# A change to a kernel

A Trainium2 kernel in Tile. Each change is traced through the code before it is run; then its result is given, and at the end why.

## The inputs

From the reference program:

~~~python
D_MODEL = 1024
BATCH = 1
SEQ = 256
DEPTH = 1
N_HEADS = 8
QK_NOPE_DIM = 64
QK_ROPE_DIM = 32
V_HEAD_DIM = 64
Q_LORA_RANK = 384
KV_LORA_RANK = 256
ROPE_BASE = 10000.0
Q_BLOCK = 128
QK_DIM = QK_NOPE_DIM + QK_ROPE_DIM
ATTN_WIDTH = N_HEADS * V_HEAD_DIM
CONV_CHANNELS = 512
CONV_KERNEL = 31
N_GROUPS = 4
EXPERTS_PER_GROUP = 8
TOP_K_IN_GROUP = 2
D_EXPERT = 128
EPS = 1e-6
SPLIT_POINTS = tuple(int(v) for v in np.cumsum([Q_LORA_RANK, KV_LORA_RANK, QK_ROPE_DIM, 2 * CONV_CHANNELS]))
IN_COLS = Q_LORA_RANK + KV_LORA_RANK + QK_ROPE_DIM + 2 * CONV_CHANNELS + 2 * D_MODEL
DEPTH_2 = 2
CHUNK = 64
N_MIXERS = 2
GDN_QK_HEADS = 8
GDN_V_HEADS = 16
GDN_HEAD_DIM = 128
GDN_QK_WIDTH = GDN_QK_HEADS * GDN_HEAD_DIM
GDN_V_WIDTH = GDN_V_HEADS * GDN_HEAD_DIM
GDN_CONV_CH = 2 * GDN_QK_WIDTH + GDN_V_WIDTH
GDN_IN_WIDTH = GDN_CONV_CH + GDN_V_WIDTH + 2 * GDN_V_HEADS
CONV_WIDTH = 4
FOX_HEADS = 16
FOX_HEAD_DIM = 64
FOX_WIDTH = FOX_HEADS * FOX_HEAD_DIM
def setup_inputs(seed=0):
    out = dict(first_inputs(seed))
    for name, value in second_inputs(seed + 1).items():
        if name != "x":
            out[name + "_2"] = value
    return out
def setup_inputs(seed=0):
    import zlib
    import numpy as np
    out = dict(_drawn_inputs(seed))
    spreads = {}
    factors = {'ada_b': 3.096,
     'norm1_g': 8.0,
     'norm2_g': 5.966,
     'q_norm_g': 8.0,
     'kv_norm_g': 8.0,
     'conv_b': 8.0,
     'conv_ln_g': 8.0,
     'conv_ln_b': 8.0,
     'router_group_b': 8.0,
     'router_expert_b': 8.0,
     'final_norm_g': 2.706,
     'ada_b_2': 3.192,
     'a_norm_w_2': 3.118,
     'b_qn_w_2': 8.0,
     'b_kn_w_2': 8.0,
     'b_f_bias_2': 27.64}
    for name, (base, spread) in spreads.items():
        noise = np.random.default_rng([zlib.crc32(name.encode()), seed]).standard_normal(out[name].shape)
        drawn = base * np.exp(spread * noise) if base else spread * noise
        out[name] = __import__('jax').numpy.asarray(drawn.astype(out[name].dtype))
    for name, factor in factors.items():
        out[name] = (out[name] * factor).astype(out[name].dtype)
    return out
~~~

## The kernel

This version passes the check below. Parts that the changes do not touch are left out, as marked.

~~~python
import math
from contextlib import ExitStack
from types import SimpleNamespace
import numpy as np
import concourse.bacc as bacc
import concourse.bass as bass
import concourse.tile as tile
from concourse import mybir
from concourse.bass_utils import run_bass_kernel_spmd
F = mybir.dt.float32
R = mybir.dt.float32r
B16 = mybir.dt.bfloat16
# ... lines 13 to 130 left out
        while self.q and (j is None or j in self.q):
# ... lines 132 to 136 left out
class Kern:
    def __init__(self, tc, ctx, inp, out, taps=None):
        self.tc, self.nc, self.ctx, self.inp, self.out, self.taps = tc, tc.nc, ctx, inp, out, taps
        self.const = ctx.enter_context(tc.tile_pool(name="const", bufs=1))
        self.wp = ctx.enter_context(tc.tile_pool(name="weights", bufs=1))
        self.sm = ctx.enter_context(tc.tile_pool(name="small", bufs=2))
        self.res = ctx.enter_context(tc.tile_pool(name="resid", bufs=1))
        self.dr = ctx.enter_context(tc.tile_pool(name="rows", bufs=4, space=bass.MemoryType.DRAM))
        self.ps = ctx.enter_context(tc.tile_pool(name="psum", bufs=1, space=PSUM))
        self.NR, self.NH = 4, 4
# ... lines 147 to 154 left out
        if self.taps is None or name not in self.taps:
# ... lines 156 to 204 left out
    def vec_load(self, rows_list):
        nc = self.nc
        n = sum(r.shape[0] for r in rows_list)
        raw = self.sm.tile([n, 128], F, name="vecraw", bufs=2)
        o = 0
        for r in rows_list:
            nc.sync.dma_start(raw[o:o + r.shape[0], :], r)
            o += r.shape[0]
        return raw
    def vec_turn(self, raw, name):
        nc = self.nc
        n = raw.shape[0]
        p = self.ptp()
        nc.tensor.transpose(p[:, :n], raw, self.ident[:n, :n])
# ... lines 219 to 221 left out
    def wdma(self, w2d, k0, kn, n0, n):
        raw = self.wp.tile([128, 2048], F, name="raw", bufs=self.NR)
        v = raw[:, :kn * n].rearrange("p (k n) -> p k n", k=kn)
# ... lines 225 to 234 left out
    def wpieces(self, w2d, ka, kb, n0, n, hl=None):
# ... lines 236 to 246 left out
        def hi(pc, v, ks, i):
            if i == 0:
                kn = pc[1]
                pair = hl() if hl else [self.wp.tile([128, 2048], R, name="hl", bufs=self.NH) for _ in range(2)]
# ... lines 251 to 264 left out
    def gemm_tok_g(self, h, ko, w2d, n0, n, evac, psum=None):
# ... lines 266 to 269 left out
        def body():
            nc, pieces = self.nc, st["pc"]
            hh, hl = h
# ... lines 273 to 280 left out
            for t, (k0, kn, whi, wlo) in order:
                for k in range(kn):
                    kk = k0 + k
                    a = hh[:, kk, t * 128:(t + 1) * 128]
                    b = hl[:, kk, t * 128:(t + 1) * 128]
# ... lines 286 to 300 left out
    def gemm_wide(self, h, ko, w2d, n0, evac, n=256, step=8):
        pts = []
        def make(ka, kb):
# ... lines 304 to 307 left out
            def body():
# ... lines 309 to 311 left out
                hh, hl = h
                (k0, kn, whi, wlo), = st["pc"]
                cost = 0.0
                for t in range(2):
                    for k in range(kn):
                        kk = k0 + k
                        a = hh[:, kk, t * 128:(t + 1) * 128]
                        b = hl[:, kk, t * 128:(t + 1) * 128]
# ... lines 320 to 331 left out
    def gemm_tok_m(self, h, ko, w2d, n0, n, evac, i0, hl=None):
        st = {}
        def load():
            st["pc"], todo = self.wpieces(w2d, 0, ko, n0, n, hl)
# ... lines 336 to 352 left out
    def gemm_parts(self, h, ko, w2d, n0, evac, parts, hl=None):
        st, pts = {}, {}
        def make(i, ts, ka, kb):
            def load():
                if i:
                    return []
                st["pc"], todo = self.wpieces(w2d, 0, ko, n0, 256, hl)
# ... lines 360 to 377 left out
    def gemm_feat_g(self, h, ko, w2d, n0, n, evac):
# ... lines 379 to 382 left out
        def body():
            nc, pieces = self.nc, st["pc"]
            hh, hl = h
            cost = 0.0
            for bp in range(n // 256):
                p = self.pmm().rearrange("p (b t) -> p b t", b=2)
                for b in range(2):
                    c0 = bp * 256 + b * 128
                    for k0, kn, whi, wlo in pieces:
                        for k in range(kn):
# ... lines 393 to 395 left out
                            nc.tensor.matmul(p[:, b, :], wa, hl[:, kk, :], start=False, stop=False)
# ... lines 397 to 415 left out
    def ada_load(self, w2d, ci, tiles=None):
        wv = w2d.rearrange("(p j) n -> p j n", j=8)
        out = []
        for hf in range(2):
            if tiles:
                raw = tiles(hf) if callable(tiles) else tiles[hf]
            elif hf and self.second:
                raw = self.ring(4, "raw4", F, 2048)
            else:
                raw = self.wp.tile([128, 2048], F, name="raw", bufs=self.NR)
            v = raw.rearrange("p (j n) -> p j n", j=4)
# ... lines 427 to 460 left out
    def ada_send(self, part, r0, ci, out, hf, strided):
        nc = self.nc
        q = self.ada_q or nc.scalar
        d = self.dr.tile([4, 512], F, name="part")
        q.dma_start(d, part[0:128:32, :])
        sl = slice(64 * hf, 64 * hf + 64)
# ... lines 467 to 484 left out
    def row_put(self, cols):
# ... lines 486 to 490 left out
        d = self.dr.tile([1024], F, name="row")
# ... lines 492 to 604 left out
    def rope_tables(self, keep, pos):
# ... lines 606 to 609 left out
        for nm, src, n in (("c", pc, 2), ("r", prow, 256)):
            if n == 2:
                hi_i, lo_i = [pool.tile([128, 2], I32, name=f"p{i}") for i in "hl"]
                hi_f, lo_f = [pool.tile([128, 2], F, name=f"pf{i}") for i in "hl"]
# ... lines 614 to 683 left out
    def block1a(self):
        nc, tc, inp, feed = self.nc, self.tc, self.inp, self.feed
        const = self.const
        with tc.tile_pool(name="p1", bufs=1) as pool, tc.manual_schedule(engines=MANUAL):
# ... lines 688 to 697 left out
            x = self.res.tile([128, 2, 1024], F, name="x")
# ... lines 699 to 771 left out
    def block1_rest(self, pool, U, x, h, crep, u, ql, kvl, qss, kss, gq, gk, vraw, craw):
# ... lines 773 to 793 left out
        def spare():
            return [self.ring(2 + i, f"hl{i}", R, 2048) for i in range(2)]
# ... lines 796 to 889 left out
        feed.finish(guq[1])
        feed.side(rope(qv[:, :, :, 64:96], qv[:, :, :, 64:96], 8), 2.0)
        feed.finish(adas[0])
        feed.pops, feed.lead = 1, 2
        for i in range(8):
            last = gate(i)
            feed.add(last, adas[2 + i])
        feed.finish(ga1)
        gt1, rowd = U("gt1r", "T0", 1024), []
        feed.chain((30.0, lambda: rowd.append(self.row_put(cols["gt1"]))), (10.0, lambda: self.row_get(rowd[0], gt1)))
        self.tap("q", q)
        self.tap("k", k)
        ah = U("ah", "T1", 4, 256, dt=R)
        al = U("al", "T2", 4, 256, dt=R)
        def turned(hd, qk, p):
            nc.scalar.activation(qk, p, AF.Copy)
        def group(i, po, rs):
            of = pool.tile([128, 2, 256], F, name="of1", tag="A2", bufs=3)
            nc.vector.reciprocal(rs, rs)
            nc.vector.tensor_tensor(of.rearrange("p t (h d) -> p t h d", h=4), po,
                                    rs[:, :, :, None].to_broadcast([128, 2, 4, 64]), OP.mult)
            def turn():
                p = self.ptp().rearrange("p (k t) -> p k t", k=2)
                for b in range(2):
                    for t in range(2):
                        nc.tensor.transpose(p[:, b, t * 128:(t + 1) * 128], of[:, t, 128 * b:128 * b + 128], ident)
                sl = slice(2 * i, 2 * i + 2)
                nc.scalar.activation(ah[:, sl, :], p, AF.Copy)
                nc.vector.tensor_sub(al[:, sl, :], p, ah[:, sl, :].bitcast(F))
                done.add(i)
            feed.later(turn, 4.0)
        s2, s3 = [[o[:, i] for i in range(4)]
                  for o in [o.rearrange("p s (a n) -> p s a n", a=2)
                            for o in (self.ring(2, "pp", F, 4, 512), self.ring(3, "qk", F, 4, 512))]]
        self.attend(pool, 8, 96, lambda t, hd: (qv[:, t, hd, :], k[:, t, hd, :]), turned,
                    lambda t: (self.maskb[:, t, :], 0), 2, 96.0 ** -0.5, lambda kt, hd: v[:, kt, hd, :],
                    group, self.ATT1_STEP, slots={"P": s2[:3], "qkT": s3[:3], "PT": [s2[3], s3[3]]})
        yh = U("yh", "H0", 8, 256, dt=R)
        yl = U("yl", "H1", 8, 256, dt=R)
        uh = U("u_hi", "T4", 4, 256, dt=R)
        ul = U("u_lo", "T5", 4, 256, dt=R)
        def wo(i):
            def ev(bp, p):
                sl = slice(4 * i + 2 * bp, 4 * i + 2 * bp + 2)
                nc.vector.tensor_mul(gates[0][:, sl, :], p, gates[0][:, sl, :])
            return self.gemm_feat_g((ah, al), 4, inp["w_o_attn"][0], 512 * i, 512, ev)
        def wc(i):
            def ev(bp, p):
                s0 = 4 * i + 2 * bp
                sl = slice(s0, s0 + 2)
                t2 = pool.tile([128, 2, 256], F, name="yt", tag="A2", bufs=3)
                nc.vector.tensor_mul(t2, p, gates[1][:, sl, :])
                nc.vector.tensor_add(t2, gates[0][:, sl, :], t2)
                nc.scalar.activation(yh[:, sl, :], t2, AF.Copy)
# ... lines 944 to 949 stand in the diff
                for t in range(2):
                    yt = pool.tile([128, 256], F, name="yg", tag="A2", bufs=3)
# ... lines 952 to 957 stand in the diff
        xt, lgp = [], []
        def copy(i):
            xt[i] = (xt[i], self.sm.tile([128, 2, 256], F, name="hft", bufs=2))
            nc.vector.tensor_copy(xt[i][1], xt[i][0])
        def route(i):
            if not lgp:
                lgp.extend(self.ptp()[:, :36] for _ in range(2))
            for k in range(2):
                for t in range(2):
                    nc.tensor.matmul(lgp[t], xt[i][1][:, k, t * 128:(t + 1) * 128], self.rw[:, 2 * i + k, :],
                                     start=i + k == 0, stop=i + k == 4)
        def router():
            a2, b2 = const.tile([128, 8], F, name="a2"), cols["b2"]
            nc.vector.scalar_tensor_tensor(a2, cols["sc2"], 1.0, self.g2, op0=OP.add, op1=OP.mult)
            self.a2s = const.tile([128, 8], F, name="a2s")
            self.b2s = cols["b2s"]
            nc.vector.scalar_tensor_tensor(self.a2s, cols["sc2s"], 1.0, self.g2s, op0=OP.add, op1=OP.mult)
            p = self.ptp()[:, :36]
            for k in range(8):
                nc.tensor.matmul(p, b2[:, k:k + 1].to_broadcast([128, 128]), self.rw[:, k, :],
                                 start=k == 0, stop=k == 7)
            nc.vector.tensor_add(self.rb, p, self.rb)
            nc.vector.tensor_tensor(self.rw, self.rw, a2[:, :, None].to_broadcast([128, 8, 36]), OP.mult)
        self.mods = [self.ada2(0, 2 + j, lambda hf, j=j: self.ring(2 * j + hf, "adam", F, 2048),
                               self.crep2b if j else None) for j in range(2)]
        def load():
            self.mods[1].todo = self.mods[1].load()
            return []
        ahead = Job(load, lambda: iter(()), split=False)
        two = [wo(0), wo(1), wc(0), wc(1), self.mods[0], w2(0), w2(1), ahead, w2(2), w2(3)]
        feed.hold = two[0]
        feed.ahead, feed.lead = self.AHEAD, 0
        feed.add(*two)
        feed.exhaust(conv)
        pm = self.ptp()[:, :256]
        for b in range(4):
            nc.tensor.matmul(pm, self.ones, cv[:, b, :], start=b == 0, stop=b == 3)
        mu = U("mu", "T5", 256)
        nc.scalar.activation(mu, pm, AF.Copy, scale=1.0 / 512)
        sq = U("csq", "T3", 4, 256)
        for b in range(4):
            nc.vector.tensor_sub(cv[:, b, :], cv[:, b, :], mu)
            nc.scalar.activation(sq[:, b, :], cv[:, b, :], AF.Square)
        feed.until(lambda: feed.q[0] is two[0] and done == {0, 1})
        for i in range(2):
            nc.scalar.activation(gates[i], gates[i], AF.Sigmoid)
        feed.hold = None
        feed.run(1.2)
        pv_ = self.ptp()
        for t in range(2):
            for b in range(4):
                nc.tensor.matmul(pv_[:, t:t + 1], sq[:, b, t * 128:(t + 1) * 128], self.ones[:, 0:1],
                                 start=b == 0, stop=b == 3)
        var = pool.tile([128, 2], F, name="cvar")
# ... lines 1012 to 1045 left out
            for t in range(2):
                for a, src in enumerate(qk_of(t, hd)):
                    nc.tensor.transpose(p[:, a, t * 128:(t + 1) * 128], src, ident)
            turned(hd, qk, p)
            st[hd]["qk"] = qk
        def score(hd):
            qk = st[hd]["qk"]
            s = self.ptp().rearrange("p (t k) -> p t k", t=2)
            for t in range(2):
                m, c0 = mask(t)
                nc.tensor.matmul(s[:, t, :nks[t]], qk[:, 0, t * 128:(t + 1) * 128], qk[:, 1, :nks[t]],
                                 start=True, stop=False)
                nc.tensor.matmul(s[:, t, c0:c0 + m.shape[-1]], self.identb, m, start=False, stop=True)
            nb = self.sm.tile([128, 2], F, name="snb", bufs=6)
            P = st[hd]["P"] = slots["P"][hd % 3] if slots else pool.tile([128, 2, 256], F, name="P", bufs=3)
            if nks[0] == 256:
                nc.vector.reduce_max(nb, s, axis=AX.X)
            else:
                for t in range(2):
                    nc.vector.reduce_max(nb[:, t:t + 1], s[:, t, :nks[t]], axis=AX.X)
            nc.vector.tensor_scalar(nb, nb, -scale, None, op0=OP.mult)
            for t in range(2):
                nc.scalar.activation(P[:, t, :nks[t]], s[:, t, :nks[t]], AF.Exp, scale=scale, bias=nb[:, t:t + 1],
                                     accum_out=rs[:, hd // 4, t, hd % 4:hd % 4 + 1])
        def pturn(hd):
            P = st[hd]["P"]
            pt = self.ptp().rearrange("p (k q) -> p k q", k=2)
            for kt, t in pairs:
                nc.tensor.transpose(pt[:, kt, t * 128:(t + 1) * 128], P[:, t, kt * 128:(kt + 1) * 128], ident)
            PT = slots["PT"][hd % 2] if slots else pool.tile([128, 2, 256], F, name="PT", bufs=2)
            if full == 2:
                nc.scalar.activation(PT, pt, AF.Copy)
            else:
                nc.scalar.activation(PT[:, 0, :], pt[:, 0, :], AF.Copy)
                nc.vector.tensor_copy(PT[:, 1, 128:], pt[:, 1, 128:])
            st[hd]["PT"] = PT
        def weigh(hd):
            i, j = hd // 4, hd % 4
            if j == 0:
                st[hd]["po"] = self.ptp().rearrange("p (t h d) -> p t h d", t=2, h=4)
            po, PT = st[4 * i]["po"], st[hd]["PT"]
            for t in range(2):
                kts = range(nks[t] // 128)
                for kt in kts:
                    nc.tensor.matmul(po[:, t, j], PT[:, kt, t * 128:(t + 1) * 128], v_of(kt, hd),
                                     start=kt == 0, stop=kt == kts[-1])
            if j == 3:
                group(i, po, rs[:, i])
        self.staged(n, (turn, score, pturn, weigh), step)
    def staged(self, n, stages, us):
        m = len(stages)
        for r in range(n + m - 1):
            for j in range(m):
                if 0 <= r - j < n:
# ... lines 1100 to 1106 stand in the diff
    CONV_RATE, ATT1_STEP, LEAD = 1.7, 1.6, 800
    DQ = "0000"
    SEQ = ["k0 k1 k2 k3", "z0 z1 v0 b0 v1 b1 z2 z3 b2 v2", "v4 v5 v6 z4 v7 z5 z6 z7", "b3 v3"]
    REST, LO_ALL = 2, True
    GATES = (2, 3)
    TURN_WAIT = (2.0, 2.0, 8.0)
    READ2, FIN2, QA = 5.0, 9.0, 1
    READ, FIN, AHEAD, ROUTE = 9.0, 9.0, 5, 2.0
    def ffn1(self, pool, nt, xs, c0, gu, wslot, x="", groups=None):
        nc, b = self.nc, 1
        M = 32 * nt
        pg = self.ptp()[:, :256]
        for ss, k in [(ss, k) for ss in (groups or [range(nt)]) for k in range(8)]:
            for s in ss:
                nc.tensor.matmul(pg[32 * s:32 * s + 32, :], xs[:, k, c0 + 32 * s:c0 + 32 * s + 32],
                                 gu[s][:, :, k * 128:(k + 1) * 128], start=k == 0, stop=k == 7)
        sg = pool.tile([128, 128], F, name="esg" + x, bufs=b)
        nc.scalar.activation(sg[:M], pg[:M, 0:128], AF.Silu)
        hid = pool.tile([128, 128], F, name="ehid" + x, bufs=b)
        nc.vector.scalar_tensor_tensor(hid[:M], pg[:M, 128:256], wslot[:M], sg[:M], op0=OP.mult, op1=OP.mult)
        return hid
    def ffn_turn(self, pool, nt, hid, x=""):
        nc = self.nc
        M = 32 * nt
        pt = self.ptp()
        nc.tensor.transpose(pt[:, :M], hid[:M, :], self.ident[:M, :M])
        hT = pool.tile([128, 128], F, name="ehT" + x, bufs=1)
        nc.vector.tensor_copy(hT[:, :M], pt[:, :M])
        return hT
    def ffn2(self, pool, nt, hT, dn, x=""):
        nc = self.nc
        M = 32 * nt
        out = []
        for n in range(2):
            py = self.ptp() if n else self.pmm()
            sl = slice(n * 512, (n + 1) * 512)
            for s in range(nt):
                nc.tensor.matmul(py[32 * s:32 * s + 32, :], hT[:, 32 * s:32 * s + 32], dn[s][n],
                                 start=True, stop=True)
            yh = pool.tile([128, 512], R, name="eyh", bufs=2)
            yl = self.sm.tile([128, 512], R, name="eyl", tag="hft", bufs=2)
            ys = self.sm.tile([128, 512], F, name="eys", tag="part", bufs=1)[:M]
            nc.vector.tensor_mul(ys, py[:M], self.gt2[:M, sl])
            nc.scalar.activation(yh[:M], ys, AF.Copy)
            nc.vector.tensor_sub(yl[:M], ys, yh[:M].bitcast(F))
            out.append((yh, yl))
        return out
    def ffn3(self, nt, ys, acc, first, last, PT, ns=(0, 1)):
        nc = self.nc
        M = 32 * nt
        for n in ns:
            yh, yl = ys[n]
            for t in range(2):
                w = PT[:M, t * 128:(t + 1) * 128]
                nc.tensor.matmul(acc[t][n], w, yh[:M], start=first, stop=False)
                nc.tensor.matmul(acc[t][n], w, yl[:M], start=False, stop=last)
    def one_hots(self, pool, iota, c0, n, slot, wk, x="x", pf=None):
# ... lines 1164 to 1217 left out
    def dyn_index(self, pool, j, tag):
# ... lines 1219 to 1221 left out
        i2 = pool.tile([128, 32], F, name="dind2" + tag)
        nc.vector.scalar_tensor_tensor(i2, self.oend, float(j), ind, op0=OP.is_gt, op1=OP.mult)
        r = pool.tile([128, 2], F, name="dr" + tag)
        nc.vector.tensor_mul(ind, i2, self.eio)
        nc.vector.reduce_sum(r[:, 0:1], ind, axis=AX.X)
        nc.vector.reduce_sum(r[:, 1:2], i2, axis=AX.X)
        nc.vector.tensor_scalar(r[:, 0:1], r[:, 0:1], 128.0, self.pidf, op0=OP.mult, op1=OP.add)
        nc.vector.tensor_scalar(r[:, 1:2], r[:, 1:2], -65536.0, 65536.0, op0=OP.mult, op1=OP.add)
        idx = pool.tile([128, 1], I32, name="didx" + tag)
        nc.vector.tensor_add(idx, r[:, 0:1], r[:, 1:2])
        return idx
    def dyn_load(self, idxs, gu, dd):
        nc, inp = self.nc, self.inp
        for d in gu + [dd]:
            nc.gpsimd.memset(d, 0.0)
        gv = inp["expert_w_gate"].rearrange("l g e (p j) f -> (l g e p) (j f)", j=8)
        uv = inp["expert_w_up"].rearrange("l g e (p j) f -> (l g e p) (j f)", j=8)
        dv = inp["expert_w_down"].rearrange("l g e f d -> (l g e f) d")
        for j, idx in enumerate(idxs):
            for dst, src in ((gu[j][:, 0, :], gv), (gu[j][:, 1, :], uv), (dd[:, j, :], dv)):
                nc.gpsimd.indirect_dma_start(out=dst, out_offset=None, in_=src,
                                             in_offset=bass.IndirectOffsetOnAxis(ap=idx[:, 0:1], axis=0),
                                             bounds_check=32 * 128 - 1, oob_is_err=False)
        return gu, [[dd[:, j, 512 * n:512 * n + 512] for n in range(2)] for j in range(len(idxs))]
    def moe_consts(self):
        nc, inp, c = self.nc, self.inp, self.const
        self.g2s = c.tile([128, 8], F, name="g2s")
        nc.sync.dma_start(self.g2s, inp["norm2_g"][0].rearrange("(p j) -> p j", j=8))
        self.rw = c.tile([128, 8, 36], F, name="rw")
        nc.sync.dma_start(self.rw[:, :, 0:32], inp["router_expert_w"][0].rearrange("(k p) n -> p k n", p=128))
        nc.sync.dma_start(self.rw[:, :, 32:36], inp["router_group_w"][0].rearrange("(k p) n -> p k n", p=128))
        self.rb = c.tile([128, 36], F, name="rb")
        nc.sync.dma_start(self.rb[:, 0:32], bcast(inp["router_expert_b"][0], 128))
        nc.sync.dma_start(self.rb[:, 32:36], bcast(inp["router_group_b"][0], 128))
        eio = self.sm.tile([128, 32], F, name="eio", tag="hft", bufs=2)
        nc.gpsimd.iota(eio, pattern=[[1, 32]], base=0, channel_multiplier=0,
                       allow_small_or_imprecise_dtypes=True)
        self.n512, self.iom, self.rev = [c.tile([128, n], dt, name=nm) for nm, n, dt in
                                         (("n512", 128, B16), ("iom", 32, F), ("rev", 32, F))]
        nc.vector.tensor_scalar(self.n512, self.identb, -512.0, None, op0=OP.mult)
        nc.vector.tensor_scalar(self.iom, eio, -512.0, None, op0=OP.add)
        nc.vector.tensor_scalar(self.rev, eio, -1.0, 32.0, op0=OP.mult, op1=OP.add)
    def moe(self, x):
        nc, tc, inp, feed = self.nc, self.tc, self.inp, self.feed
        with tc.tile_pool(name="p2", bufs=1, reuse_waits="tile") as pool:
            made = {}
            def T(name, *shape, dt=F):
                if name not in made:
                    made[name] = pool.tile([128] + list(shape), dt, name=name)
                return made[name]
            gate = inp["expert_w_gate"].rearrange("l g e (p j) f -> (l g e) p (j f)", j=8)
            up = inp["expert_w_up"].rearrange("l g e (p j) f -> (l g e) p (j f)", j=8)
            down = inp["expert_w_down"].rearrange("l g e f d -> (l g e) f d")
# ... lines 1275 to 1291 stand in the diff
                elif q == 7:
                    nc.sync.dma_start(by_columns(e), down[28:32, :, 512 * (s - 4):512 * (s - 4) + 512]
                                      .rearrange("e f d -> f e d"))
                else:
                    s2 = 4 * q + 2 * (s - 4)
                    nc.sync.dma_start(e, down[s2:s2 + 2].rearrange("e f d -> f e d"))
            def by_columns(e):
                return e.rearrange("p a n -> p (a n)").rearrange("p (e n) -> p e n", e=4)
            def ahead(q):
                for i in range(6 * q, 6 * q + 6):
                    if i not in loaded:
                        eload(i)
            def spare():
                if not extra:
                    extra.extend(ering(t) for t in ("r1", "raw"))
                return extra
            def quad(q):
                ahead(q)
                e = [loaded[6 * q + s] for s in range(6)]
                if q == 7:
                    return e[:4], [[by_columns(o)[:, s] for o in e[4:]] for s in range(4)]
                return e[:4], [[e[4 + s // 2][:, s % 2, 512 * n:512 * n + 512] for n in range(2)] for s in range(4)]
            with tc.manual_schedule(engines=MOE_MANUAL):
                def own(name, *shape, dt=F, bufs=1):
                    return [pool.tile([128] + list(shape), dt, name=name, bufs=bufs) for _ in range(bufs)][0]
                self.xnp = [T(n, 2, 8, 128, dt=R) for n in ("xnh", "xnl")]
                hot = own("hot", 2, 288, dt=R)
                own("PTs", 256, dt=R, bufs=2)
                own("eyh", 512, dt=R, bufs=2)
                own("xs8", 8, 32)
                OH = T("OH", 2, 2, 32)
                T("e2", 2, 32)
                for t in ("ex0", "ex1", "ex2", "ex3"):
                    made[t] = ering(t)
                own("xs", 8, 256)
                self.gt2 = T("gt2r", 1024)
                for n in ("esg", "ehid", "ehT"):
                    own(n, 128)
                for n in ("oh1q", "oh2q", "so", "rks"):
                    T(n, 2, 32)
                tio, iota = T("tio", 256, dt=B16), T("iota", 32)
                made["ex4"] = ering("ex4")
                feed.add(self.mods[1])
                for k, i in enumerate(self.EFIRST):
                    if k == 5:
                        nc.sync.dma_start(self.gt2, bcast(self.gt2d, 128))
                    eload(i)
            iom, rev, n512 = self.iom, self.rev, self.n512
            tid = T("tid", 2)
            for o, pat, b, m in ((iota, [[1, 32]], 0, 0), (tid, [[128, 2]], 1, 1), (tio, [[1, 256]], 1, 0)):
                nc.gpsimd.iota(o, pattern=pat, base=b, channel_multiplier=m, allow_small_or_imprecise_dtypes=True)
            self.eio = iota[:, 0:32]
            xp = pool.tile([128, 2, 8, 128], F, name="xs", bufs=1)
            rows = [x[:, t].rearrange("q (p j) -> q j p", j=8) for t in range(2)]
            for t in range(2):
                nc.gpsimd.tensor_copy(xp[:, t, :, 0:96], rows[t][:, :, 0:96])
            with tc.manual_schedule(engines=MOE_MANUAL | {ET.DVE}):
                warm = T("warm", 1)
                nc.gpsimd.memset(warm, 0.0)
# ... lines 1351 to 1356 stand in the diff
                    nc.vector.scalar_tensor_tensor(lg[:, t, :], self.lgp[t], r[:, t:t + 1], self.rb,
                                                   op0=OP.mult, op1=OP.add)
                self.tap("lg", lg)
                def first_max(src, m, n, name, op=OP.is_equal, oh=None):
                    eq = T(name + "q", 2, n)
                    mr = T(name + "r", 2)
                    for t in range(2):
                        nc.vector.scalar_tensor_tensor(eq[:, t, :], src[:, t, :], m[:, t:t + 1], rev[:, 0:n],
                                                       op0=OP.is_equal, op1=OP.mult)
                    nc.vector.reduce_max(mr, eq, axis=AX.X)
                    oh = T(name, 2, n) if oh is None else oh
                    nc.vector.tensor_tensor(oh, rev[:, None, 0:n].to_broadcast([128, 2, n]),
                                            mr[:, :, None].to_broadcast([128, 2, n]), op)
                    return oh
                gl = lg[:, :, 32:36]
                gm = T("gm", 2)
                nc.vector.reduce_max(gm, gl, axis=AX.X)
                ge = T("ge", 2, 4)
                nc.vector.tensor_tensor(ge, gl, gm[:, :, None].to_broadcast([128, 2, 4]), OP.subtract)
                nc.scalar.activation(ge, ge, AF.Exp)
                nc.scalar.activation(self.crep2b, self.crep2, AF.Copy)
                for t in range(2):
                    nc.scalar.activation(self.xnp[0][:, t], xp[:, t], AF.Copy, scale=r[:, t:t + 1])
                ohg = first_max(gl, gm, 4, "ohg", OP.not_equal)
                lm4 = T("lm", 2, 4, 8)
                nc.vector.scalar_tensor_tensor(lm4, ohg[:, :, :, None].to_broadcast([128, 2, 4, 8]), NEG,
                                               lg[:, :, 0:32].rearrange("p t (g e) -> p t g e", g=4),
                                               op0=OP.mult, op1=OP.add)
                lm = lm4.rearrange("p t g e -> p t (g e)")
                m1 = T("m1", 2)
                nc.vector.reduce_max(m1, lm, axis=AX.X)
                oh1 = first_max(lm, m1, 32, "oh1", oh=OH[:, 0])
                e2 = T("e2", 2, 32)
                nc.vector.scalar_tensor_tensor(e2, oh1, NEG, lm, op0=OP.mult, op1=OP.add)
                mx2 = T("mx2", 2)
                nc.vector.reduce_max(mx2, e2, axis=AX.X)
                dd = T("dd", 2)
                nc.vector.tensor_sub(dd, mx2, m1)
                nc.scalar.activation(dd, dd, AF.Exp)
                nc.scalar.activation(warm, warm, AF.Silu)
                self.ada_q = nc.gpsimd
                feed.run(100.0)
                self.ada_q = None
                oh2 = first_max(e2, mx2, 32, "oh2", oh=OH[:, 1])
                mm = T("mm2", 2, 32, dt=B16)
                nc.vector.tensor_add(mm, oh1, oh2)
                prk = self.ptp()
                rk = prk[:, 0:64].rearrange("p (t e) -> p t e", t=2)
                cnt_ = prk[:, 64:96]
                for t in range(2):
                    nc.tensor.matmul(rk[:, t], n512, mm[:, t], start=True, stop=False)
                    if t:
                        nc.tensor.matmul(rk[:, 1], self.onesb, mm[:, 0], start=False, stop=False)
                    nc.tensor.matmul(rk[:, t], self.tribf, mm[:, t], start=False, stop=True)
# ... lines 1411 to 1416 left out
            with tc.manual_schedule(engines=MOE_MANUAL):
# ... lines 1418 to 1474 left out
                self.moe_loop(pool, x, iota, iom, rk, wk, hot, at, bw, tio, overflow, etile, quad, ahead, spare)
# ... lines 1476 to 1480 left out
    def moe_loop(self, pool, x, iota, iom, rk, wk, hot, at, bw, tio, overflow, etile, quad, ahead, spare):
# ... lines 1482 to 1485 left out
        xs[8] = pool.tile([128, 8, 32], F, name="xs8", bufs=1)
        ws8 = pool.tile([128, 1], F, name="ws8")
        def pair(m):
            xp = pool.tile([128, 8, 256], F, name="xs", bufs=1)
            xs[2 * m], xs[2 * m + 1] = xp[:, :, 0:128], xp[:, :, 128:256]
            n, outs = 256, [(xp, 0, 256)]
            if m == 1:
                n, outs = 288, outs + [(xs[8], 256, 288)]
            self.gather(hot, n, outs, m == 0)
            if m < 3:
                self.picks(hot, iom, rk, m + 1)
        def weights(i):
            q = order[i]
            if q < 8:
                st[q]["w"] = quad(q)
            if q == 2:
                gu, dn = [etile()], etile()[:, 0:1, :]
                st[8]["w"] = self.dyn_load(late["didx"], gu, dn)
        def s1(i):
            q = order[i]
            s = st[q]
            s["nt"] = 4 if q < 8 else 1
            s["hid"] = self.ffn1(pool, s["nt"], xs[q], 0, s["w"][0], self.slots[:, 8 + q:9 + q] if q < 8 else ws8,
                                 groups=[(0, 1), (2, 3)] if i == 8 else None)
        def s2(i):
            s = st[order[i]]
            s["y"] = self.ffn2(pool, s["nt"], s["hT"], s["w"][1])
        def turn(i):
            s = st[order[i]]
            s["hT"] = self.ffn_turn(pool, s["nt"], s["hid"])
        def side(i):
            q = order[i]
            PT = st[q]["PT"] = pool.tile([128, 256], R, name="PTs", bufs=2)
            if q < 8:
                nc.vector.tensor_scalar(PT, tio, self.slots[:, q:q + 1], None, op0=OP.is_equal)
            else:
                self.slot_side(pool, late["pw"], 0, 32, PT, ws8)
        def s3(i, *ns):
            q = order[i]
            s = st[q]
            self.ffn3(s["nt"], s["y"], self.acc, i == 0, i == 8, s["PT"], ns)
        weights(0)
        pair(0)
        p = self.ptp()[:, :16]
        for k in range(2):
            for t in range(2):
                for g in range(4):
                    nc.tensor.matmul(p[32 * g:32 * g + 32], at[:, k, t], bw[:, k, t, g], start=k + t == 0, stop=k + t == 2)
        self.slots = pool.tile([128, 16], F, name="slots")
        nc.vector.tensor_copy(self.slots, p)
        acc = self.acc = [[self.pmm(), self.ptp()] for _ in range(2)]
        side(0)
        tot, late["slots"], late["didx"] = overflow()
        late["pw"], _ = self.one_hots(pool, iota, 0, 32, late["slots"], wk, "8", hot[:, :, 256:288])
# ... lines 1540 to 1545 stand in the diff
            else:
                if i > 1:
                    s1(i)
                else:
                    pair(1)
                s3(i - 1, 0)
                turn(i)
                s3(i - 1, 1)
            if i in (1, 4):
                feed.round()
            if i == 2:
                rv = nc.values_load(tot[0:1, 0:1], min_val=0, max_val=16)
                tc.mark_branch_hint_location('spill', 'LikelyTaken', sorted(MANUAL, key=str))
            if 0 < i < 8:
                weights(i + 1)
            if i in (2, 3):
                ahead(i + 2)
            if i < 8:
                side(i + 1)
            if i in (4, 6):
                pair((i + 1) // 2)
            if i == 4:
                self.spill(pool, rv, late["slots"], wk, iota, x, acc, spare)
            s2(i)
            if i in (0, 4, 5):
                ahead({0: 3, 4: 6, 5: 7}[i])
        s3(8, 0, 1)
    def spill(self, pool, rv, slots, wk, iota, x, acc, spare):
        nc, tc = self.nc, self.tc
        def tiles(j):
            with tc.If(rv > j, label="spill" if j == 1 else None):
                pwx, pfx = self.one_hots(pool, iota, 32 * j, 32, slots, wk)
                gux, dnx = spare()
                dnx = dnx[:, 0:1, :]
                self.dyn_load([self.dyn_index(pool, j, "m")], [gux], dnx)
                wsx = pool.tile([128, 1], F, name="wsx", bufs=1)
                PTx = self.const.tile([128, 256], R, name="PTx", tag="crep1", bufs=1)
                xsx = pool.tile([128, 8, 32], F, name="xsx", tag="xs8", bufs=1)
                self.slot_side(pool, pwx, 0, 32, PTx, wsx)
                self.gather_few(pfx, xsx)
                hT = self.ffn_turn(pool, 1, self.ffn1(pool, 1, xsx, 0, [gux], wsx), "x")
                ys = self.ffn2(pool, 1, hT, [[dnx[:, 0, 512 * n:512 * n + 512] for n in range(2)]], "x")
                self.ffn3(1, ys, acc, False, False, PTx)
                if j < 15:
                    tiles(j + 1)
        tiles(1)
    def join(self, U, acc, x, gf, mid):
        nc = self.nc
        ss = self.sm.tile([128, 2, 2, 2], F, name="jss", bufs=1)
        xg = U("xg", "P0", 2, 1024)
        gf, junk = gf[:, 0:1024], gf[:, 1024:2048].bitcast(B16).rearrange("p (a n) -> p a n", a=2)
        for n in range(2):
            sl = slice(512 * n, 512 * n + 512)
            for t in range(2):
# ... lines 1600 to 1643 left out
    def ada2(self, i, j, tiles=None, crep=None):
# ... lines 1645 to 1661 left out
    def block2_setup(self):
# ... lines 1663 to 1677 left out
        raw = self.vec_load([inp["a_conv_w_2"][0].rearrange("t (b c) -> (t b) c", c=128)])
        def turn():
            self.aconv = self.vec_turn(raw, "aconv")
            nc.vector.tensor_scalar(self.qw[0:64], self.qw[0:64], kw[0:64], 0.125, op0=OP.mult, op1=OP.mult)
        self.feed.later(turn, 40.0)
    def layer_a(self, acc, x):
        tc, nc = self.tc, self.nc
        with tc.tile_pool(name="p3", bufs=1, reuse_waits="tile") as pool, \
                tc.tile_pool(name="p3d", bufs=1, space=bass.MemoryType.DRAM) as dram, \
# ... lines 1687 to 1691 left out
    def gdn(self, pool, dram, acc, x):
# ... lines 1693 to 1799 left out
        xg, dg, resid = self.join(U, acc, x, gf, mid)
# ... lines 1801 to 1950 left out
        TX = self.wp.tile([128, 32, 64], F, name="TX", tag="raw", bufs=self.NR)
# ... lines 1952 to 2138 left out
        def silu(p, sl, tl, n, then=None, wait=0.4):
# ... lines 2140 to 2190 left out
    def layer_b(self, x):
        tc = self.tc
        with tc.tile_pool(name="p4", bufs=1, reuse_waits="tile") as pool, \
                tc.manual_schedule(engines=MANUAL):
            self.fox(pool, x)
    def fox(self, pool, x):
# ... lines 2197 to 2200 left out
        h = [pool.tile([128, 8, 256], R, name="h4" + n, tag="h" + n, bufs=1) for n in "hl"]
# ... lines 2202 to 2237 left out
        of = pool.tile([128, 4, 2, 256], F, name="of", tag="X", bufs=1)
# ... lines 2239 to 2273 left out
        xg = []
        def proj(i, parts, hl=None):
            sl = slice(256 * i, 256 * i + 256)
            def ev(t, p):
                y = self.sm.tile([128, 512], F, name="yg", tag="hft", bufs=2)[:, 0:256]
                nc.vector.tensor_mul(y, p, gate[:, sl])
                nc.vector.tensor_add(x[:, t, sl], x[:, t, sl], y)
                nc.scalar.activation(y, x[:, t, sl], AF.Square, accum_out=self.ssq4[:, t, i:i + 1])
                eng = nc.vector if i == 3 else nc.gpsimd
                eng.tensor_tensor(xg[0][:, t, sl], x[:, t, sl], gout[:, sl], OP.mult)
                if i == 3:
                    final(t)
            return self.gemm_parts((oh, ol), 8, inp["b_w_out_2"][0], 256 * i, ev, parts, hl)
        def final(t):
            ss = self.sm.tile([128, 1], F, name="fss")
            nc.vector.reduce_sum(ss, self.ssq4[:, t], axis=AX.X)
            r = self.rstd(ss, 1.0 / 1024, 1)
            for c, eng in ((slice(0, 512), nc.vector), (slice(512, 1024), nc.scalar)):
                o = xg[0][:, t, c]
                if eng is nc.vector:
                    eng.tensor_scalar(o, o, r, None, op0=OP.mult)
                else:
                    eng.activation(o, o, AF.Copy, scale=r)
                nc.sync.dma_start(self.out[0, t * 128:(t + 1) * 128, c], o)
        ja, jb = [proj(i, [((0, 1), 0, 6), ((0, 1), 6, 8)]) for i in range(2)]
        jc, jd = [proj(i, [((0,), 0, 6), ((0,), 6, 8), ((1,), 0, 8)],
                       lambda t=t: [pool.tile([128, 2048], R, name=n + "w", tag=n, bufs=1) for n in t])
                  for i, t in ((2, ("hh", "hl")), (3, ("qa", "ka")))]
        out = [ja[0], jb[0], jc[0], ja[1], jb[1], jc[1], jd[0], jd[1], jc[2], jd[2]]
        feed.add(*out)
        feed.hold = out[0]
        self.attend(pool, 16, 66, lambda t, hd: (qa[:, t, hd, :], ka[:, t, hd, :]), turned,
                    lambda t: (self.causb, 128 * t), 1, 1.0, lambda kt, hd: v[:, kt, 64 * hd:64 * hd + 64],
                    group, self.ATT2_STEP, need)
        feed.ahead, feed.far = 6, True
        feed.prime()
        gate_mul(3, nc.vector)
        feed.until(lambda: len(split) == 3)
        self.row_get(fx.row, gate)
        feed.run(100.0)
        gate_turn(3)
        feed.due, feed.hold = 0.0, None
        xg.append(pool.tile([128, 2, 1024], F, name="xg4", tag="X", bufs=1))
        feed.finish()
class Tiles:
    def __init__(self, tiles):
        self.tiles = tiles
    def __getitem__(self, ix):
        p, k, t = ix
        return self.tiles[k // 4][p, k % 4, t]
def build(tc, inp, out, taps=None, stop=None):
    with ExitStack() as ctx:
        kern = Kern(tc, ctx, inp, out, taps)
        kern.constants()
# ... lines 2328 to 2333 stand in the diff
                kern.layer_b(x)
        if taps is not None and stop is not None:
            tc.nc.sync.dma_start(out.rearrange("o (t p) d -> p (o t) d", p=128), x)
def kernel(**inputs):
    nc = bacc.Bacc("TRN2", target_bir_lowering=False, num_devices=1, dynamic_dma_scratch_size=4096)
    arrays, aps = {}, {}
    for name, a in inputs.items():
        a = np.ascontiguousarray(a)
        arrays[f"in_{name}_dram"] = a
        aps[name] = nc.dram_tensor(f"in_{name}_dram", a.shape, mybir.dt.from_np(a.dtype),
                                   kind="ExternalInput").ap()
    out = nc.dram_tensor("out_0_dram", (1, S, D), F, kind="ExternalOutput").ap()
    with tile.TileContext(nc) as tc:
        build(tc, aps, out)
    r = run_bass_kernel_spmd(nc, [arrays], core_ids=[0])
    return r.results[0]["out_0_dram"]
~~~

## The check

Each version is built for the chip and then run in the instruction-level simulator with its race detector on. The run must end, and the outputs must be finite and agree with the reference within bounds. A version can fail by a data race, a semaphore race, a deadlock, NaN or inf, wrong values, a read of memory that it has not written, or a refusal by the build. The simulator fills memory that was never written with NaN and refuses most reads of bytes that still belong to an earlier tile. Tile gives a tile its slot at its first write; tiles of one tag take their slots in the order in which the code first writes them, while other ready work may be reordered; a deadlock over slots is found when the kernel is built.

## Change 1, to the kernel above

~~~diff
--- before.py
+++ after.py
@@ -944,6 +944,7 @@
                 nc.vector.tensor_sub(yl[:, sl, :], t2, yh[:, sl, :].bitcast(F))
             return self.gemm_feat_g((uh, ul), 4, inp["w_conv_out"][0], 512 * i, 512, ev)
         self.ssq4 = const.tile([128, 2, 4], F, name="ssq4")
+        self.xd = self.dr.tile([128, 2, 1024], F, name="xrows", bufs=1)
         def w2(i):
             def ev(p):
                 sl = slice(256 * i, 256 * i + 256)
@@ -952,6 +953,7 @@
                     nc.vector.tensor_mul(yt, p[:, t, :], gt1[:, sl])
                     nc.vector.tensor_add(x[:, t, sl], x[:, t, sl], yt)
                     nc.scalar.activation(yt, x[:, t, sl], AF.Square, accum_out=self.ssq4[:, t, i:i + 1])
+                nc.scalar.dma_start(self.xd[:, :, sl], x[:, :, sl])
                 feed.chain((1.5, lambda: xt.append(self.feat_t(x, 2 * i))), (0.0, lambda: copy(i)),
                            (self.ROUTE, lambda: route(i)))
             return self.gemm_tok_g((yh, yl), 8, inp["w_out"][0], 256 * i, 256, ev)
@@ -1100,7 +1102,7 @@
                     stages[j](r - j)
                     self.feed.run(us)
     ECYC = ["r4", "r0", "r1", "raw", "raw", "raw", "raw", "hl", "ex2", "ex3", "ex4", "ex0",
-            "ex1", "hl", "hl", "hl", "r2", "r3"]
+            "ex1", "hl", "hl", "hl", "r2", "r3", "x"]
     EFIRST = [0, 8, 9, 10, 1, 2, 11, 12, 3, 4, 5, 6, 7, 13, 14, 15, 16, 17]
     ATT2_STEP, ORDER = 1.35, "a1b2c3"
     M0, NG, POPS = 6.0, 1, 2
@@ -1275,17 +1277,17 @@
             def etile(i=None):
                 if i is None:
                     i, cnt[0] = cnt[0], cnt[0] + 1
-                tag = self.ECYC[i % 18]
+                tag = self.ECYC[i % 19]
                 return made.pop(tag) if tag in made else ering(tag)
             def ering(tag):
-                pl, n = {"raw": (self.wp, self.NR), "hl": (self.wp, self.NH)}.get(
+                pl, n = {"raw": (self.wp, self.NR), "hl": (self.wp, self.NH), "x": (self.res, 1)}.get(
                     tag, (self.rg if tag[0] == "r" else pool, 1))
                 return pl.tile([128, 2048], F, name="ew", tag=tag, bufs=n).rearrange("p (a n) -> p a n", a=2)
-            cnt = [18]
+            cnt = [19]
             loaded, extra = {}, []
             def eload(i):
                 q, s = divmod(i, 6)
-                e = loaded[i] = etile(i if i < 18 else None)
+                e = loaded[i] = etile(i if i < 19 else None)
                 if s < 4:
                     nc.sync.dma_start(e[:, 0, :], gate[4 * q + s])
                     nc.sync.dma_start(e[:, 1, :], up[4 * q + s])
@@ -1351,6 +1353,7 @@
                 nc.scalar.activation(warm, warm, AF.Exp)
                 for t in range(2):
                     nc.scalar.activation(xp[:, t, :, 96:128], rows[t][:, :, 96:128], AF.Copy)
+                eload(18)
                 r = self.rstd_parts(self.ssq4, 1024)
                 lg = T("lg", 2, 36)
                 for t in range(2):
@@ -1540,6 +1543,9 @@
         s1(0)
         weights(1)
         for i in range(9):
+            if i == 7:
+                self.x = self.res.tile([128, 2, 1024], F, name="x")
+                nc.sync.dma_start(self.x, self.xd)
             if i == 0:
                 s1(1)
                 turn(0)
@@ -2328,6 +2334,7 @@
         x = kern.block1a()
         if stop != "1a":
             acc = kern.moe(x)
+            x = kern.x
         if stop not in ("1a", "1"):
             kern.layer_a(acc, x)
             if stop != "2a":
~~~

### Trace

1. The hunks in order.
 - `self.xd`: a DRAM tile [128, 2, 1024], F, in pool "rows", `bufs=1`.
 - `w2` `ev`: a DMA on the scalar queue from `x[:, :, sl]` to `self.xd[:, :, sl]`.
 - `ECYC`: entry 18 is "x", and the list has 19 entries.
 - `etile`: modulus 19; `ering` maps "x" to `self.res` with one slot; `cnt` starts at 19; `eload` passes its own index below 19.
 - `moe`: `eload(18)` after the last copy of `rows` into `xp`.
 - `moe_loop`: at `i == 7` a new `self.x` tile in `self.res`, loaded from `self.xd` by sync.
 - `build`: `x = kern.x` after `moe`.

2. Who fills `xd`? The body of `ev` does `tensor_add(x[:, t, sl], ...)` for t = 0 and 1, then Square on ACT, then the DMA. With i = 0..3, `sl` covers 0:256, 256:512, 512:768 and 768:1024, for both t. The jobs w2(0) to w2(3) are all in `two`. All 1024 columns are therefore written under `xd` before `nc.sync.dma_start(self.x, self.xd)`. Both sides are 128 × 2 × 256 fp32, with no cast and no PSUM, which suits a scalar-queue DMA. The Trainium skill (DMA: Bandwidth & Descriptors) says that DMAs through one engine are not ordered and that a dependent one must wait on the first one's completion semaphore. `xd` is a pool tile, so the reload carries tracked dependencies on all four stores, and their semaphores are waited for.

3. Is `x` final when it is stored? Each column slice is added to once, in its own `ev`, and the store follows both t additions. Nothing printed in `moe`, `moe_loop` or `spill` writes `x`; `spill` takes `x` as a parameter and does not use it. The value restored is the value wanted.

4. Do the old `x` and the weight tile share a slot? `x` is made with `name="x"` and no tag, the weights with `tag="x"`. That a name serves as the tag shows in `own("xs", ...)` and the later `name="xs"` tiles. The shapes are 2·1024·4 = 8192 bytes and 2048·4 = 8192 bytes, with `bufs=1`, so the slot does not grow.

5. Does a reader of the old `x` come after `eload(18)`? The readers are: the `feat_t(x, 2 * i)` chains, the four stores, `gpsimd.tensor_copy(xp[:, t, :, 0:96], ...)`, and the ACT copies of 96:128. The last two are written directly above `eload(18)`. The `feat_t` chains feed `copy` and `route`, whose `lgp` is read just below as `self.lgp[t]`, and nothing between emits feed work; hence they were emitted earlier. The load waits for the release of `x`. Lines 1418 to 1474, 1476 to 1480 and 1482 to 1485 are left out, so a read of `x` there cannot be tested.

6. Can the new entry on the sync queue block? Before it stand the 18 loads of `EFIRST`, among them 16 and 17 on r2 and r3, which wait for the "adam" tiles of `mods[1]`, run in `feed.run(100.0)` below. Does that run need sync work behind load 18? `self.ada_q = nc.gpsimd` sends the ada rows through gpsimd. The logits, softmax and `xnp` use `xp`, `lgp` and `rb`, none of which comes from load 18. So no cycle forms: load 18 simply lands late, and its first reader is the fourth quad.

7. The cycle by hand. `order` is in left-out lines. Quad q=2 makes the tiles of q=8. The pairs at i = 1, 4, 6, the spill's reuse of "xs8" at i = 4 and `groups` at i = 8 fit 0, 1, 2, 3, 8, 4, 5, 6, 7.
 - i = 0, `ahead(3)`: 18 is already in `loaded`; 19..23 take cnt 19..23, entries 0..4: r4, r0, r1, raw, raw. In r4, r0 and r1 they replace tiles 0..2 of quad 0, read by s1(0); the raw slots hold tiles 3..6, read by s1(0), s2(0) and s1(1), all already emitted.
 - i = 1, `weights(2)`: cnt 24 and 25, entries 5 and 6, both raw. They replace the two of the raw tiles 3..6 that are left; their readers s1(0), s2(0) and s1(1) are all already emitted.
 - i = 2, `ahead(4)`: cnt 26..31, entries 7..12: hl, ex2, ex3, ex4, ex0, ex1. Tiles 7..11 are quad 1; tile 12 is quad 2, read by s1(2) in that trip.
 - i = 3, `ahead(5)`: cnt 32..37, entries 13..18: three hl, r2, r3, x. Tiles 13..17 are quad 2, done by s2(2). The x entry replaces tile 18, quad 3 gate/up, read by s1(3) in that trip.

8. The rest of the trips. At i = 4, `spare` takes r1 (occupied by load 21, read by s1(3)) and raw (load 22, read by s2(3)); both are past. `ahead(6)`, after s2(4), takes cnt 38..43: r4, r0, r1, raw, raw, raw. The raw slots hold load 23, the dynamic gate/up, the dynamic down tile (now raw instead of hl) and the spare's; their last reader s2(4) precedes. At i = 5, `ahead(7)` takes cnt 44..49: raw, hl, ex2, ex3, ex4, ex0. The raw slot left over is one of those four, past as well; the others hold loads 24..28 of quad 4, read by s1(5) and s2(5) before. No tile asks for a slot whose readers come later in the code.

9. Is tag "x" free at i = 7? cnt 37 is load 35: 35 = 6·5 + 5, the second down tile of quad 5. Quad 5 is position 6, so its reader is s2(6) at the end of trip 6. The reload stands at the head of trip 7, after it. The next x-tag count would be 56, and the last used is 49, so no weight tile lands on the restored `x`. The reload is the last sync work seen in the loop: `ahead(7)` was issued at i = 5, so its wait holds up no weight load.

10. Does later code get the right object? `kern.moe(x)` returns `acc`, then `x = kern.x`, and `layer_a`, `join`, `layer_b` and the debug output take that tile, written whole by the reload. The reload stands in `moe_loop`, outside any `tc.If`, so it always runs. Pool `res` outlives `moe`. `made` has no key "x", so `made.pop(tag)` cannot return a stale tile.

11. Weighing. The riskiest new access is the reload of `x` into a slot used twice by weights. It closes on `if i == 7:`, standing after s2(6), and on the four tracked stores into `xd`. The remaining doubt is a read of the old `x` in left-out lines. The forecast is a pass.

Verdict before the run: it passes the check (chance of passing: 85 in 100).

### Result

The version passed the check. It also gave the right result on a Trainium2 chip.

## Why change 1 passed

A near version deadlocked:

~~~text
DeadlockException: Deadlock detected!
Tile ew_2880 (needed by I-2881, InstDMACopy from kernel.py::1292) is waiting for a slot of tag 'x' of pool 'resid' (bufs=1); all of that tag's slots are held by x_124.
If the tiles on a line above must be live at the same time, raise bufs= for their tag or give some of them another tag.
  line 2348, in kernel: with tile.TileContext(nc) as tc:
~~~

From that version to this one:

~~~diff
--- before.py
+++ after.py
@@ -1104,5 +1104,5 @@
     ECYC = ["r4", "r0", "r1", "raw", "raw", "raw", "raw", "hl", "ex2", "ex3", "ex4", "ex0",
             "ex1", "hl", "hl", "hl", "r2", "r3", "x"]
-    EFIRST = [0, 8, 9, 10, 1, 2, 11, 12, 3, 4, 5, 6, 7, 13, 14, 15, 16, 17, 18]
+    EFIRST = [0, 8, 9, 10, 1, 2, 11, 12, 3, 4, 5, 6, 7, 13, 14, 15, 16, 17]
     ATT2_STEP, ORDER = 1.35, "a1b2c3"
     M0, NG, POPS = 6.0, 1, 2
@@ -1354,4 +1354,5 @@
                 for t in range(2):
                     nc.scalar.activation(xp[:, t, :, 96:128], rows[t][:, :, 96:128], AF.Copy)
+                eload(18)
                 r = self.rstd_parts(self.ssq4, 1024)
                 lg = T("lg", 2, 36)
@@ -1543,4 +1544,7 @@
         weights(1)
         for i in range(9):
+            if i == 7:
+                self.x = self.res.tile([128, 2, 1024], F, name="x")
+                nc.sync.dma_start(self.x, self.xd)
             if i == 0:
                 s1(1)
@@ -2331,4 +2335,5 @@
         if stop != "1a":
             acc = kern.moe(x)
+            x = kern.x
         if stop not in ("1a", "1"):
             kern.layer_a(acc, x)
~~~

The fragile place is slot reuse. `x` and the new weight tile share tag "x" of `self.res` with one slot, so a weight write must wait until every access of the old `x` is over. That Tile rule appears in the message: all slots of tag 'x' of pool 'resid' are held by x_124.

Two things keep it right here. `eload(18)` stands after the last printed copies of `rows` into `xp`. `self.x`, filled from `self.xd`, together with `x = kern.x`, gives `layer_a` and `layer_b` a new tile, so the old one can end before the expert loop.

The near version lacked the reload and `x = kern.x`, and had 18 at the end of `EFIRST`. Its old `x` was therefore still used by `fox` (`nc.vector.tensor_add(x[:, t, sl], x[:, t, sl], y)`). That work follows the experts, whose fourth quad needs load 18, and load 18 needed the slot: a cycle found at build. Whether the early position alone would deadlock was not run.

The reload is safe because the weight in that slot, load 35, is last read in `s2(6)` (in the order that step 7 infers), before `if i == 7:`, and because the four scalar-queue stores cover all 1024 columns of `xd`.

The trace in hindsight. The forecast was right. Steps 5, 9 and 10 decided it: the old readers precede `eload(18)`, the reload follows the last reader of load 35, and later layers take the new tile. No conclusion is found false, but step 5's list of readers is incomplete: it leaves out the `tensor_add` and the Square in `ev`, which also read `x` and stand before the stores, so its conclusion holds. The counts recompute: loads 30 to 35 take counts 32 to 37, entries 13 to 18, and the last count used is 49, short of 56. Step 7 guessed `order`, and step 5 rested on left-out lines in `moe`; the pass settles both as far as the outcome goes. The near message confirms step 4's shared tag. Steps 5 and 10 name the pieces that the near version lacked.

To carry over. When a long-lived tile's only slot is lent to other data, check that every later user takes a reloaded tile, that the old tile's last access stands before the borrowing write or needs neither that write nor the work queued behind it, and that the same holds for the borrower's last reader and the reload.
